# A change to a kernel

A Trainium2 kernel in raw Bass. Each change is traced through the code before it is run; then its result is given, and at the end why.

## The inputs

From the reference program:

~~~python
D_MODEL = 1024
BATCH = 1
SEQ = 512
DEPTH = 1
CHUNK = 64
EPS = 1e-6
NEG_INF = -1e30
CONV_CH = 512
CONV_K = 31
N_Q_HEADS = 8
N_KV_HEADS = 2
HEAD_DIM = 64
Q_GROUP = N_Q_HEADS // N_KV_HEADS
ATTN_WIDTH = N_Q_HEADS * HEAD_DIM
KV_WIDTH = N_KV_HEADS * HEAD_DIM
WINDOW = 128
WINDOW_CHUNKS = WINDOW // CHUNK
BAND = WINDOW_CHUNKS * CHUNK
N_BRANCH = 2
OFF_CONV = 0
OFF_Q = OFF_CONV + 2 * CONV_CH
OFF_K = OFF_Q + ATTN_WIDTH
OFF_V = OFF_K + KV_WIDTH
OFF_GATE = OFF_V + KV_WIDTH
IN_COLS = OFF_GATE + N_BRANCH * D_MODEL
PEER_HEADS = 8
PEER_NKEYS = 128
PEER_N = PEER_NKEYS * PEER_NKEYS
PEER_QDIM = 256
PEER_HALF = PEER_QDIM // 2
PEER_TOPK = 16
PEER_BLOCK = 128
N_MOD = 6
kernel_name = "hybrid_conv_swa_peer_block"
_drawn_inputs = setup_inputs
def setup_inputs(seed: int = 0) -> dict:
    key = jax.random.key(seed)
    ks = jax.random.split(key, 24)
    f32 = jnp.float32
    nrm = lambda k, shape, sc: jax.random.normal(k, shape, f32) * sc
    return {
        "x": nrm(ks[0], (BATCH, SEQ, D_MODEL), 1.0),
        "c": nrm(ks[1], (BATCH, D_MODEL), 1.0),
        "w_ada": nrm(ks[2], (DEPTH, D_MODEL, N_MOD * D_MODEL), D_MODEL ** -0.5),
        "b_ada": nrm(ks[3], (DEPTH, N_MOD * D_MODEL), 0.02),
        "g_norm1": 1.0 + nrm(ks[4], (DEPTH, D_MODEL), 0.02),
        "w_in": nrm(ks[5], (DEPTH, D_MODEL, IN_COLS), D_MODEL ** -0.5),
        "w_dw": nrm(ks[6], (DEPTH, CONV_K, CONV_CH), CONV_K ** -0.5),
        "b_dw": nrm(ks[7], (DEPTH, CONV_CH), 0.02),
        "ln_g": 1.0 + nrm(ks[8], (DEPTH, CONV_CH), 0.02),
        "ln_b": nrm(ks[9], (DEPTH, CONV_CH), 0.02),
        "w_conv_out": nrm(ks[10], (DEPTH, CONV_CH, D_MODEL), CONV_CH ** -0.5),
        "w_attn_out": nrm(ks[11], (DEPTH, ATTN_WIDTH, D_MODEL), ATTN_WIDTH ** -0.5),
        "attn_sinks": nrm(ks[12], (DEPTH, N_Q_HEADS), 0.5),
        "w_out": nrm(ks[13], (DEPTH, D_MODEL, D_MODEL), D_MODEL ** -0.5),
        "g_norm2": 1.0 + nrm(ks[14], (DEPTH, D_MODEL), 0.02),
        "w_pq": nrm(ks[15], (DEPTH, D_MODEL, PEER_HEADS * PEER_QDIM), D_MODEL ** -0.5),
        "sub_keys": nrm(ks[16], (DEPTH, PEER_HEADS, 2, PEER_NKEYS, PEER_HALF), PEER_HALF ** -0.5),
        "peer_u": nrm(ks[17], (DEPTH, PEER_N, D_MODEL), D_MODEL ** -0.5),
        "peer_v": nrm(ks[18], (DEPTH, PEER_N, D_MODEL), PEER_TOPK ** -0.5),
        "g_final": 1.0 + nrm(ks[19], (D_MODEL,), 0.02),
    }
def setup_inputs(seed=0):
    import zlib
    import numpy as np
    out = dict(_drawn_inputs(seed))
    spreads = {}
    factors = {'b_ada': 2.745,
     'g_norm1': 5.462,
     'b_dw': 6.081,
     'ln_g': 27.589,
     'ln_b': 27.118,
     'attn_sinks': 8.0,
     'g_norm2': 16.569,
     'g_final': 7.839}
    for name, (base, spread) in spreads.items():
        noise = np.random.default_rng([zlib.crc32(name.encode()), seed]).standard_normal(out[name].shape)
        drawn = base * np.exp(spread * noise) if base else spread * noise
        out[name] = jnp.asarray(drawn.astype(out[name].dtype))
    for name, factor in factors.items():
        out[name] = (out[name] * factor).astype(out[name].dtype)
    return out
~~~

## The kernel

This version passes the check below. Parts that the changes do not touch are left out, as marked.

~~~python
import math
import numpy as np
import concourse.bass as bass
from concourse import mybir
from contextlib import ExitStack
P = 128
D = 1024
T = 512
KT = D // P
TB = T // P
CT = 4
TAPS = 31
HEADS = 8
HD = 64
PAIRS = HEADS // 2
KEYS = 256
PH = 8
NK = 128
TOPK = 16
# ... lines 20 to 26 stand in the diff
EPS = 1e-6
DB = TB - 1
DT = DB * P
XT = NK
HT = 32
PIECES = DT // HT
PRING = 2
EVERY = 4
EARLY = XT // EVERY
GAP = 10
KEPT = 5
# ... lines 38 to 43 stand in the diff
TURNS = XT // BODY
P_CONV, P_QKV, P_GATE, P_PROJ, P_WOUT, P_PQ, STREAM = 0, 4, 7, 15, 19, 23, 31
FRONT = 2 * P_PROJ
# ... lines 47 to 60 left out
N_LIST = N_PQ + 2 * PH
BANKS = 4
def build(nc, stream, wada, skT, xT, cols, rows, biasd, identd, puT, pu, pv, gmat, hsave, out):
    f32, f32r, i32, u32 = mybir.dt.float32, mybir.dt.float32r, mybir.dt.int32, mybir.dt.uint32
    ALU, ACT, AX = mybir.AluOpType, mybir.ActivationFunctionType, mybir.AxisListType
    NEG = -3.0e38
    with ExitStack() as ctx:
        def sb(name, shape, dt=f32):
            return ctx.enter_context(nc.sbuf_tensor(name, shape, dt))
        def sem(name):
            return ctx.enter_context(nc.semaphore(name))
# ... lines 72 to 78 left out
        alo = place.enter_context(nc.sbuf_tensor("alo", [P, KT, T], f32r))
        ahi = place.enter_context(nc.sbuf_tensor("ahi", [P, KT, T], f32r))
        whi01 = place.enter_context(nc.sbuf_tensor("whi01", [P, 2, D], f32r))
        place.close()
        big = sb("big", [P, 22 * D])
        wring = big[:, 0:8 * D].rearrange("p (s j k c) -> p s j k c", s=4, j=2, k=KT)
        hT = big[:, 8 * D:12 * D].rearrange("p (k t) -> p k t", k=KT)
        nT = big[:, 12 * D:16 * D].rearrange("p (k t) -> p k t", k=KT)
        mid = big[:, 16 * D:22 * D]
        low = sb("low", [P, 4 * D])
# ... lines 89 to 91 left out
        colv = sb("colv", [P, 208])
        rowv = sb("rowv", [P, HEADS + D])
        ident = sb("ident", [P, P])
# ... lines 95 to 99 left out
        stats = sb("stats", [P, 2 * T])
        std, rstd = stats[:, 0:T], stats[:, T:2 * T]
        nsink = sb("nsink", [P, HEADS])
        attnT = sb("attnT", [P, PAIRS, T])
# ... lines 104 to 108 left out
        ptsb = sb("ptsb", [P, 2, 4, P])
        att = sb("att", [P, 8 * T])
        vT = att[:, 0:T]
        vtok = att[:, 5 * T:6 * T].rearrange("p (b d) -> p b d", b=TB)
        sq = att[:, 6 * T:8 * T].rearrange("p (a t) -> p a t", a=2)
        ssb = att[:, 0:2 * T].rearrange("p (r e k) -> p r e k", r=2, e=2)
        pexp = att[:, 2 * T:4 * T].rearrange("p (r e k) -> p r e k", r=2, e=2)
        nmx = sb("nmx", [P, 2, 2])
        mx = sb("mx", [P, 2, 2])
        rs = sb("rs", [P, 2, 2])
# ... lines 119 to 125 stand in the diff
        gsum = sb("gsum", [P, TB * PH])
        iotan = sb("iotan", [P, NK])
        zeros = sb("zeros", [P, P])
        ssum = sb("ssum", [P, TB])
        sstd = sb("sstd", [P, TB])
        srstd = sb("srstd", [P, TB])
# ... lines 132 to 149 left out
        late_ring = [sg[:, :, :].rearrange("p a t -> p (a t)"), qT[:, 0:2, :].rearrange("p a t -> p (a t)"),
                     low[:, 2 * D:3 * D], low[:, 3 * D:4 * D]]
        def taken(i):
            return sum(1 for c in range(i + 1) if c not in DIRECT)
# ... lines 154 to 157 left out
        def ada_count(i):
            return 16 * SLOT[:i + 1].count(SLOT[i])
        def ada_before(i):
# ... lines 161 to 167 stand in the diff
        b_dw, ln_g, ln_b = colv[:, 64:68], colv[:, 68:72], colv[:, 72:76]
        w_dw = colv[:, 76:76 + CT * TAPS].rearrange("p (m k) -> p m k", m=CT)
        ccol = colv[:, 200:208]
# ... lines 171 to 178 left out
        hot = low[:, 0:2 * D].rearrange("p (s b k a) -> p s b k a", s=2, b=TB, k=TOPK)
        A4 = attnT[:, :, :].rearrange("p m (b h k) -> p m b h k", h=PH, k=TOPK)
        bests, gw, isel, jsel = (A4[:, q] for q in range(4))
        eight = lambda o: att[:, o:o + TB * 2 * TOPK]
# ... lines 183 to 185 left out
        best, pos, seg, low4, sh, mask, c15 = (
            att[:, 768 + q * 64:768 + (q + 1) * 64].rearrange("p (b k) -> p b k", b=TB) for q in range(7))
        vidx, pos, seg, low4, sh, mask, c15 = (a.bitcast(u32) for a in (vidx, pos, seg, low4, sh, mask, c15))
# ... lines 189 to 195 stand in the diff
        piece = big[:, 2 * D:10 * D].rearrange("p (a i t) -> p a i t", a=PRING, i=NK)
        ohj = low[:, 0:2 * D].rearrange("p (s j) -> p s j", j=NK)
        ohi = low[:, 2 * D:4 * D].rearrange("p (s j) -> p s j", j=NK)
        lists = att[:, 0:3 * DT].rearrange("p (q t) -> p q t", q=3)
        ugap = [big[:, q * D:(q + 1) * D] for q in GPLACE]
        aside = att[:, 1216:1216 + (GAP - KEPT) * DT].rearrange("p (n t) -> p n t", n=GAP - KEPT)
        uraw = big[:, 0:2 * D].rearrange("p (s f) -> p s f", s=2)
# ... lines 203 to 210 stand in the diff
        u_row = [row[:, q, :] for q in range(4)] + [low[:, q * D:(q + 1) * D] for q in range(4)]
        v_row = [row[:, q, :] for q in range(4)] + [big[:, (10 + q) * D:(11 + q) * D] for q in range(4)]
        graw = att[:, 0:8 * DT].rearrange("p (s h a t) -> p s h a t", s=2, h=PIECES, a=4)
        gel = att[:, 8 * DT:10 * DT].rearrange("p (s t) -> p s t", s=2)
        ps = ctx.enter_context(nc.psum_tensor("ps", [P, 8, 512], f32))
# ... lines 216 to 257 left out
        merged = sem("merged")
        attn_projected, attn_merged = sem("attn_projected"), sem("attn_merged")
        sc_done, sc_ready, sc_free = sem("sc_done"), sem("sc_ready"), sem("sc_free")
# ... lines 261 to 267 stand in the diff
        side_done, side_free = sem("side_done"), sem("side_free")
        h_saved, h_here = [sem(f"h_saved{e}") for e in range(2)], sem("h_here")
        u_here, v_here, g_here = ([sem(f"{w}_here{e}") for e in range(2)] for w in "uvg")
        ugap_here = [sem(f"ugap_here{q}") for q in range(8)]
        early_moved, ulo_early = sem("early_moved"), sem("ulo_early")
        uhi_ready, ulo_ready, vhi_ready, vlo_ready = (sem(f"{w}_ready") for w in ("uhi", "ulo", "vhi", "vlo"))
        u_done, v_done = sem("u_done"), sem("v_done")
        gel_ready, a_ready, ahi_ready, alo_ready = (sem(f"{w}_ready") for w in ("gel", "a", "ahi", "alo"))
        idx_ready = sem("idx_ready")
        g_last = sem("g_last")
        slot_copied, pool_turn = sem("slot_copied"), sem("pool_turn")
# ... lines 279 to 286 stand in the diff
            eng.wait_ge(bank_free[n % BANKS], n // BANKS + 1)
        block = ctx.enter_context(nc.Block())
        @block.sync
        def _(sp):
            sp.dma_start(colv[:, :], cols).then_inc(small_here, 16)
# ... lines 292 to 306 left out
            for i in range(2 * KT):
                load_ada(i)
                if i == 0:
                    sp.dma_start(ident[:, :], identd).then_inc(ident_here, 16)
# ... lines 311 to 343 left out
            def load_u(n, e):
                sp.dma_start(uraw[:, e, :], puT[bass.ds(n, 1), :, :].rearrange("a p f -> (a p) f")
                             ).then_inc(u_here[e], 16)
            for n in range(GAP):
                if n < 6:
                    sp.wait_ge(pair_begun, STREAM + 2 + n // 2)
                else:
                    sp.wait_ge(u_done, max(q for q in range(n) if GPLACE[q] == GPLACE[n]) + 1 + 2)
                sp.dma_start(ugap[n], puT[n, :, :]).then_inc(ugap_here[GPLACE[n]], 16)
# ... lines 353 to 365 stand in the diff
                    if rest_after(n) == j:
                        sp.wait_ge(ulo_early, n - GAP + 1)
                        load_u(n + 2, n % 2)
                if p % 8 == 7:
                    k = p // 8
                    sp.wait_ge(g_taken, j + 1 + 4)
                    sp.dma_start(gmat[k:k + 1, :, :].rearrange("a p f -> (a p) f"),
                                 piece[:, k % PRING, :, :].rearrange("p i t -> p (i t)")
# ... lines 374 to 385 stand in the diff
                                     ).then_inc(v_here[e], 16)
            def load_v(g, e):
                sp.wait_ge(vlo_ready, g * BODY + 2 * e + 2)
                sp.dma_start(vraw[:, e % 2, :, :],
                             pv[bass.ds((g * BODY + 2 * e) * P, 2 * P), :].rearrange("(a p) f -> p a f", p=P)
# ... lines 391 to 405 stand in the diff
                        load_v(g, e)
                    for _ in range(1 if e % 2 else 2):
                        if not (last and i >= LATE - 2):
# ... lines 409 to 411 left out
            sp.wait_ge(ulo_early, EARLY - GAP + 1)
# ... lines 413 to 417 left out
            sp.wait_ge(alo_ready, EVERY * (-(-8 * D // DT)) + 3)
# ... lines 419 to 425 left out
        def _(pool):
            nc.gpsimd.memset(ones[:, :], 1.0).then_inc(consts, 1)
            nc.gpsimd.memset(zeros[:, :], 0.0).then_inc(consts, 1)
# ... lines 429 to 438 left out
            def select_half(h, e, half, done):
# ... lines 440 to 445 left out
                dst = (isel, jsel)[half]
# ... lines 447 to 462 left out
            with pool.Fori(0, PH // 2 - 1) as h2:
                for e in range(2):
                    select(h2 * 2 + e, e, h2 * (2 * STEPS) + e * STEPS)
            select(PH - 2, 0, (PH - 2) * STEPS)
            def fetch(table, places, it, r0, first=False):
                for half in range(2):
                    if not first or half:
                        pool.wait_ge(row_used, it * (2 * DOTS) + (r0 + half * DOTS - ROWBUF + 1))
                    nc.gpsimd.tensor_copy(islot[:, half, :], eidx[:, bass.ds(it * (2 * DOTS) + half * DOTS, DOTS)]
# ... lines 472 to 474 left out
                    for s in range(DOTS):
# ... lines 476 to 478 left out
                            nc.gpsimd.sem_inc(pool_turn, 1)
                        nc.gpsimd.indirect_dma_start(
# ... lines 481 to 490 stand in the diff
                fetch(pu, u_row, it, 0)
            pool.wait_ge(alo_ready, EVERY * (-(-4 * D // DT)) + 3)
            with pool.Fori(0, NROWS // (2 * DOTS)) as it:
                fetch(pv, v_row, it, NROWS)
        @block.tensor
        def _(pe):
# ... lines 497 to 500 left out
            def column_sum(o, sq0, k, count):
                pe.wait_ge(sq_ready, sq0 + k + 1)
                mm = nc.tensor.matmul(o, ones[:, :], sq[:, (sq0 + k) % 2, :], start=(k == 0), stop=(k == count - 1))
                mm.then_inc(sq_used if k < count - 1 else tile_done, 1)
            def column_sums(n, sq0, count):
                o = bank(n)
                for k in range(count):
                    column_sum(o, sq0, k, count)
# ... lines 509 to 714 left out
            def hidden(n, e, early=False):
                if not early:
                    pe.wait_ge(ulo_ready, n - (EARLY - 1))
                else:
                    pe.wait_ge(ulo_early, n - GAP + 1)
                pe.wait_ge(gel_ready, n + 1)
                for k in range(KT):
                    hi, lo = (Us[:, e, w, k * P:(k + 1) * P] for w in range(2))
                    for a, b in ((hi, 0), (hi, 1), (lo, 0)):
                        mm = nc.tensor.matmul(ps[:, 6 + e, XTOK:DT], a, xs[:, b, k, XTOK:DT],
                                              start=(k == 0 and a is hi and b == 0), stop=(k == KT - 1 and a is lo))
                mm.then_inc(u_done, 1)
            def hidden_gap(n):
                pe.wait_ge(ugap_here[GPLACE[n]], 16 * GPLACE[:n + 1].count(GPLACE[n]))
                pe.wait_ge(gel_ready, n + 1)
                mm = product(ps[:, gap_bank[n], XTOK:DT], lambda k: ugap[n][:, k * P:(k + 1) * P],
                             lambda k: nT[:, k, P + XTOK:T])
                mm.then_inc(u_done, 1)
            def clear(e):
                nc.tensor.matmul(ps[:, e, 0:XTOK], zeros[:, :], ones[:, 0:XTOK], start=True, stop=True)
            clear(0)
            clear(1)
            for n in range(GAP - 1):
                if n == 2:
                    pe.wait_ge(xlo_ready, KT)
                    pe.wait_ge(side_free, 2 * TB + 4)
# ... lines 741 to 749 stand in the diff
            for q, src in enumerate((gw, jsel, isel)):
                if q == 0:
                    pe.wait_ge(gate_in, 1)
                else:
                    pe.wait_ge(list_in, q)
                o = bank(N_LIST + q)
                for b in range(DB):
                    mm = nc.tensor.transpose(o[:, b * P:(b + 1) * P],
                                             src[:, b + 1, :, :].rearrange("p h k -> p (h k)"), ident[:, :])
                mm.then_inc(tile_done, 1)
            hidden_gap(GAP - 1)
# ... lines 761 to 797 left out
            def dense_turn(g, last=False, first=False):
                for d in range(BODY):
                    nxt = d + 1
                    if nxt % EVERY != EVERY - 1 and not (last and nxt == BODY):
                        i = nxt - nxt // EVERY
# ... lines 803 to 811 stand in the diff
                    else:
                        output(g * BODY + d, d % 2, first and d == 0)
            hidden(EARLY, 0, True)
# ... lines 815 to 820 left out
        def _(act):
# ... lines 822 to 824 left out
            def squares(src, n0, used, count, need):
                for k in range(count):
# ... lines 827 to 829 left out
                    f(sq[:, (n0 + k) % 2, :], src(k), ACT.Square).then_inc(sq_ready, 1)
# ... lines 831 to 843 left out
            def w_round(j):
# ... lines 845 to 850 left out
                f(whi[j % HIS], wring[:, p % 4, j % 2, :, :].rearrange("p k c -> p (k c)"), ACT.Copy).then_inc(whi_ready, 1)
# ... lines 852 to 862 left out
            for j in range(2 * P_GATE):
# ... lines 864 to 871 left out
                else:
                    c = j - 2 * CT
                    dst = vT if c == 0 else kT[:, :] if c == 1 else qT[:, c - 2, :]
# ... lines 875 to 879 left out
                    if c == 2:
                        act.wait_ge(vtok_done, 1)
                        f(vtok[:, :, :].rearrange("p b d -> p (b d)"), PT_B, ACT.Copy).then_inc(vtok_ready, 1)
                w_round(j + HIS)
            def att_evac(a):
# ... lines 885 to 888 left out
                f(view(ptsb[:, a % 2, :, :].rearrange("p c q -> p (c q)")), view(PT_B), ACT.Copy).then_inc(pt_ready, 1)
# ... lines 890 to 893 left out
            def gate_evac(a):
                act.wait_ge(gate_done, a + 1)
                f(gates[:, a, :], ps[:, 4 + a % 2, :], ACT.Copy).then_inc(gate_taken, 1)
# ... lines 897 to 933 left out
            for m in range(CT):
                act.wait_ge(yn_ready, m + 1)
                f(y[:, m, :], y[:, m, :], ACT.Silu, scale=ln_g[:, m:m + 1], bias=ln_b[:, m:m + 1]).then_inc(silu_ready, 1)
# ... lines 937 to 945 left out
            for k in range(KT):
# ... lines 947 to 950 left out
                f(mparts[:, 0, k, :], gates[:, k, :], ACT.Copy).then_inc(merged_hi, 1)
# ... lines 952 to 964 left out
            for k in range(KT):
                act.wait_ge(n_ready, k + 1)
                f(xs[:, 0, k, :], nT[:, k, P:T], ACT.Copy).then_inc(xhi_ready, 1)
            for half in range(2):
                act.wait_ge(side_done, half + 1)
                f(g2row[:, half * T:(half + 1) * T], ps[:, 6 + half, :], ACT.Copy).then_inc(side_free, 1)
# ... lines 971 to 974 left out
            def round_u(n, e, g):
                act.wait_ge(u_here[e], g * 16 + 16)
                act.wait_ge(u_done, n + 1)
                f(Us[:, e, 0, :], uraw[:, e, :], ACT.Copy).then_inc(uhi_ready, 1)
            def two_heads(h2, last=False):
                h = h2 * 2
                for e in range(2):
                    for half in range(2):
                        n0 = N_PQ + 2 * e + half
                        act.wait_ge(tile_done, h * 2 + n0 + 1)
                        f(qh[:, e, half, :], ps[:, n0 % BANKS, :], ACT.Copy).then_inc(bank_free[n0 % BANKS], 1)
                    act.wait_ge(sc_done, h + e + 1)
                    act.wait_ge(sc_free, h + e + 1)
                    for c in range(2):
                        i = f(sc[:, e, 4 * c:4 * c + 4, :].rearrange("p r n -> p (r n)"), ps[:, 4 + c, :], ACT.Copy)
# ... lines 990 to 992 left out
                    f(n_tok[:, e * T:(e + 1) * T], ps[:, 6 + e, :], ACT.Copy).then_inc(side_free, 1)
                    act.wait_ge(side_free, h + e + 3)
                    act.dma_start(hsave[:, bass.ds((h + e) * T, T)], n_tok[:, e * T:(e + 1) * T]).then_inc(h_saved[e], 16)
            with act.Fori(0, PH // 2 - 1) as h2:
# ... lines 997 to 999 left out
            nc.scalar.sem_inc(gel_ready, 2)
            nc.scalar.sem_inc(uhi_ready, GAP)
            for e in range(2):
                nc.scalar.sem_inc(u_here[e], 16 * ((GAP + 1 - e) // 2))
            two_heads(PH // 2 - 1, True)
            for half in range(2):
# ... lines 1006 to 1018 stand in the diff
                if n == GAP - 1:
                    for q in (0, 2):
                        i = N_LIST + q
                        act.wait_ge(tile_done, i + 1)
                        f(lists[:, 2 - q, :], ps[:, i % BANKS, 0:DT], ACT.Copy).then_inc(bank_free[i % BANKS], 1)
                gelu_early(n)
# ... lines 1025 to 1045 stand in the diff
                        gelu_early(n)
# ... lines 1047 to 1052 stand in the diff
            nc.scalar.sem_inc(v_done, 2)
            nc.scalar.sem_inc(vlo_ready, 4)
            nc.scalar.sem_inc(a_ready, 8)
            def deviation(b):
# ... lines 1057 to 1059 left out
                f(sstd[:, b:b + 1], ssum[:, b:b + 1], ACT.Sqrt, bias=eps[:, 0:1], scale=1.0 / D).then_inc(y_std, 1)
            def dense_turn(g, last=False, weigh=False):
                for d in range(BODY):
                    o = g * BODY + d
                    nxt = d + 1
                    if nxt % EVERY != EVERY - 1 and not (last and nxt == BODY):
                        i = nxt - nxt // EVERY
                        round_u(g * LATE + (EARLY + i), i % 2, g * (LATE // 2) + (EARLY + i) // 2)
                    if d % EVERY != EVERY - 1:
# ... lines 1069 to 1072 left out
                        f(gel[:, i % 2, :], ps[:, 6 + i % 2, 0:DT], ACT.Gelu).then_inc(gel_ready, 1)
                    act.wait_ge(v_here[d // 2 % 2], g * (BODY * 4) + (d // 4 + 1) * 16)
# ... lines 1075 to 1078 left out
                    f(Vl[:, 0, :] if last and d == BODY - 1 else Vs[:, d % 2, 0, :], vraw[:, d // 2 % 2, d % 2, :], ACT.Copy).then_inc(vhi_ready, 1)
# ... lines 1080 to 1084 left out
                    f(Al[:, 0, :] if last and d == BODY - 1 else As[:, d % 2, 0, :], act_t, ACT.Copy).then_inc(ahi_ready, 1)
                    if last and d == BODY - 2:
                        deviation(0)
                    if weigh and d == UB % BODY:
                        act.wait_ge(row_used, NROWS)
                        f(dots[:, :], dots[:, :], ACT.Gelu).then_inc(gelu_ready, 1)
# ... lines 1091 to 1099 left out
        def _(dve):
            v = nc.vector
            count = [0]
            def step(ins):
                count[0] += 1
                ins.then_inc(dve_step, 1)
            def settled():
                dve.wait_ge(dve_step, count[0])
            def scale_rows(stage, between=None):
# ... lines 1109 to 1112 left out
                for k in range(KT):
# ... lines 1114 to 1117 left out
                    v.tensor_tensor(nT[:, k, :], hT[:, k, :], rstd, ALU.mult).then_inc(scaled, 1)
# ... lines 1119 to 1139 left out
            def n1_rest(k, at):
                dve.wait_ge(dve_step, at)
                v.tensor_tensor(alo[:, k, :], nT[:, k, :], ahi[:, k, :].bitcast(f32), ALU.subtract).then_inc(n1lo_ready, 1)
# ... lines 1143 to 1180 left out
            def first_coefficients():
# ... lines 1182 to 1184 left out
                v.scalar_tensor_tensor(coef[:, 0, :], mod[:, KT:2 * KT], 1.0, g1, ALU.add, ALU.mult).then_inc(mod_ready, 1)
# ... lines 1186 to 1217 left out
            for a in range(TB * PAIRS):
# ... lines 1219 to 1227 left out
                v.tensor_tensor(ssb[:, a % 2, :, c0:KEYS], S[:, :, c0:KEYS], bias[:, 2 * m:2 * m + 2, c0:KEYS],
                                ALU.add).then_inc(s_biased, 1)
# ... lines 1230 to 1232 left out
                v.scalar_tensor_tensor(nmx[:, a % 2, :], mx[:, a % 2, :], -1.0, nsink[:, 2 * m:2 * m + 2],
                                       ALU.mult, ALU.min).then_inc(nmx_ready, 1)
# ... lines 1235 to 1250 left out
            for k in range(1, CT):
                if k > 1:
                    dve.wait_ge(y_summed, k - 1)
                v.tensor_tensor(rstd, y[:, 0, :] if k == 1 else rstd, y[:, k, :], ALU.add).then_inc(y_summed, 1)
            def sum_ln(k):
# ... lines 1256 to 1258 left out
                v.tensor_tensor(std, sq[:, 0, :] if k == 1 else std, sq[:, k % 2, :], ALU.add).then_inc(lsum_ready, 1)
# ... lines 1260 to 1276 left out
            for m in range(CT):
                v.tensor_tensor(y[:, m, :], y[:, m, :], rstd, ALU.mult).then_inc(yn_ready, 1)
# ... lines 1279 to 1291 left out
            for d in range(KT):
# ... lines 1293 to 1300 left out
                v.tensor_tensor(gates[:, d, :], gates[:, d, :], gates[:, KT + d, :], ALU.add).then_inc(merged, 1)
# ... lines 1302 to 1309 left out
            def sum_square(k):
# ... lines 1311 to 1313 left out
                v.tensor_tensor(std, sq[:, 0, :] if k == 1 else std, sq[:, k % 2, :], ALU.add).then_inc(sum_ready, 1)
            dve.wait_ge(mod_ready, 2)
            for d in range(KT):
                n = N_WOUT + d
                dve.wait_ge(tile_done, n + 1)
                v.scalar_tensor_tensor(hT[:, d, :], ps[:, n % BANKS, :], mod[:, 2 * KT + d:2 * KT + d + 1], hT[:, d, :],
                                       ALU.mult, ALU.add).then_inc(bank_free[n % BANKS], 1)
# ... lines 1321 to 1453 left out
            dve.wait_ge(pos_ready, PH)
            for half in range(2):
                step(v.tensor_tensor(hot[:, half], hot[:, half], vidf[1][:, :, half, :].unsqueeze(2)
                                     .broadcast_to([P, TB, TOPK, TOPK]), ALU.mult))
            hot_at = count[0]
            dve.wait_ge(sm_exp, 1)
            gv = gw.rearrange("p b h k -> p (b h) k")
            step(v.tensor_reduce(gsum[:, :], gv, axis=AX.X, op=ALU.add))
            settled()
            step(v.reciprocal(gsum[:, :], gsum[:, :]))
            settled()
            v.tensor_tensor(gv, gv, gsum[:, :].unsqueeze(2).broadcast_to([P, TB * PH, TOPK]), ALU.mult
                            ).then_inc(gate_in, 1)
            dve.wait_ge(dve_step, hot_at)
            dve.wait_ge(sel_free, PH)
            for half, dst in ((1, jsel), (0, isel)):
                v.tensor_reduce(dst[:, :, PH - 1, :], hot[:, half], axis=AX.X, op=ALU.add).then_inc(list_in, 1)
            dve.wait_ge(list_in, 2)
            v.scalar_tensor_tensor(eidx[:, XTOK:NROWS], isel[:, 0, :, :].rearrange("p h k -> p (h k)"), float(NK),
                                   jsel[:, 0, :, :].rearrange("p h k -> p (h k)"), ALU.mult, ALU.add
                                   ).then_inc(idx_ready, 1)
            v.scalar_tensor_tensor(eidx1, isel[:, 1, :, :].rearrange("p h k -> p (h k)"), float(NK),
# ... lines 1476 to 1482 stand in the diff
            def rest_early(n):
                dve.wait_ge(uhi_ready, n + 1)
                v.tensor_tensor(Us[:, n % 2, 1, :], uraw[:, n % 2, :], Us[:, n % 2, 0, :].bitcast(f32), ALU.subtract
                                ).then_inc(ulo_early, 1)
            for j in range(BUILT):
                c, i = j % 4, j + SKIP
                dve.wait_ge(oh_used, j + 1 + 8)
                v.tensor_tensor(ohj[:, 4 * c:4 * c + 4, :], iotan[:, :].unsqueeze(1).broadcast_to([P, 4, NK]),
                                lists[:, 1, 4 * i:4 * i + 4].unsqueeze(2).broadcast_to([P, 4, NK]), ALU.is_equal)
# ... lines 1492 to 1494 left out
                for t in range(4):
                    tok = 4 * i + t
                    mm = v.tensor_scalar(ohi[:, 4 * c + t, :], iotan[:, :], lists[:, 0, tok:tok + 1],
                                         lists[:, 2, tok:tok + 1], ALU.is_equal, ALU.mult)
                mm.then_inc(oh_ready, 1)
                for n in range(GAP, EARLY):
# ... lines 1501 to 1508 left out
            def weigh(g, d):
                o, a = g * BODY + d, d % 2
                if d % EVERY == EVERY - 1:
                    act_t = early[:, bass.ds(g * (BODY // EVERY) + d // EVERY, 1), :].rearrange("p a t -> p (a t)")
                else:
                    i = d - d // EVERY
                    dve.wait_ge(gel_ready, g * LATE + (EARLY + i + 1 + 2))
                    act_t = gel[:, i % 2, :]
                dve.wait_ge(g_here[(d // 4 + 1) % 2], g * 32 + (d // 8 + 1) * 16)
                ga = act_t.rearrange("p (h t) -> p h t", h=PIECES)
                v.tensor_tensor(ga, ga, graw[:, (d // 4 + 1) % 2, :, d % 4, :], ALU.mult).then_inc(a_ready, 1)
# ... lines 1520 to 1524 left out
                v.tensor_tensor(A[:, 1, :], act_t, A[:, 0, :].bitcast(f32), ALU.subtract).then_inc(alo_ready, 1)
            def row_wait(r):
# ... lines 1527 to 1555 stand in the diff
                i.then_inc(row_used, 1)
            def residual(b):
                if b >= 1:
                    dve.wait_ge(v_done, XT + b)
                src = acc[:, 0, :] if b == 0 else ps[:, 2 * b - 2:2 * b, :].rearrange("p h d -> p (h d)")
                if b == 0:
                    settled()
                step(v.tensor_tensor(yout[:, b, :], src, g2row, ALU.mult))
                settled()
                v.tensor_tensor(yout[:, b, :], yout[:, b, :], h_tok[:, b, :], ALU.add).then_inc(y_sum, 1)
            def norm(b):
                dve.wait_ge(y_std, b + 1)
                step(v.reciprocal(srstd[:, b:b + 1], sstd[:, b:b + 1]))
                settled()
                v.scalar_tensor_tensor(yout[:, b, :], yout[:, b, :], srstd[:, b:b + 1], gfin, ALU.mult, ALU.mult
                                       ).then_inc(y_out, 1)
            for g in range(TURNS):
                for d in range(BODY):
# ... lines 1574 to 1586 left out
                    if o == XT - 5:
                        dve.wait_ge(row_used, 2 * NROWS)
# ... lines 1589 to 1611 left out
def kernel(x, c, w_ada, b_ada, g_norm1, w_in, w_dw, b_dw, ln_g, ln_b, w_conv_out, w_attn_out, attn_sinks, w_out,
# ... lines 1613 to 1643 left out
    gmat = nc.dram_tensor("gmat", (PIECES, P, NK * HT), _mybir.dt.float32, kind="Internal").ap()
# ... lines 1645 to 1648 left out
~~~

## The check

Each version is built for the chip and then run in the instruction-level simulator with its race detector on. The run must end, and the outputs must be finite and agree with the reference within bounds. A version can fail by a data race, a semaphore race, a deadlock, NaN or inf, wrong values, a read of memory that it has not written, or a refusal by the build. The simulator fills memory that was never written with NaN and refuses most reads of bytes that still belong to an earlier tile. The race detector takes semaphore waits and drains, with what follows from them, as order. Queue order serves between TensorE's matmuls and transposes, except in the row-tile case below; on another engine it does not order a compute instruction's write after an earlier compute instruction's read, whatever the distance. It also counts as data races, when nothing orders them, two engines on one PSUM bank and 32-partition quadrant, reads included; two matmuls from different row tiles of one tiling mode into one bank and quadrant; and two Pool instructions in which different Q7 cores both read or both write the same 16 partitions, the cores being counted from each operand's start partition. A wait on an engine's compute instruction covers its earlier compute instructions. Most reads of SBUF or PSUM bytes last written under another tensor's name are refused, padding included.

## Change 1, to the kernel above

~~~diff
--- before.py
+++ after.py
@@ -20,7 +20,9 @@
 SLOTS = PH * TOPK
 ROWBUF = 8
 DOTS = 8
-XTOK = 16
+EXT = 16
+NEXT = 2
+XTOK = EXT * NEXT
 NROWS = XTOK + SLOTS
 UB = 60
 VE = 122
@@ -38,6 +40,7 @@
 GPLACE = (6, 7, 0, 1, 2, 3, 6, 7, 2, 3)
 GROUPS = DT // 4
 SKIP = XTOK // 4
+FIRST = SKIP // 8
 BUILT = GROUPS - SKIP
 BODY = 16
 LATE = BODY - BODY // EVERY
@@ -119,7 +122,7 @@
         es = sb("es", [P, 2, 2])
         den = sb("den", [P, 2, 2])
         rden = sb("rden", [P, 2, 2])
-        dots = sb("dots", [P, NROWS])
+        dots = colv[:, 0:NROWS]
         act_w = sb("act_w", [P, NROWS])
         islot = sb("islot", [P, 2, DOTS], i32)
         eidx = sb("eidx", [P, NROWS], i32)
@@ -161,7 +164,8 @@
             return max([c for c in range(i) if SLOT[c] == SLOT[i]], default=-1)
         xs = sb("xs", [P, 2, KT, DT], f32r)
         As = sb("As", [P, 2, 2, DT], f32r)
-        nrep = low[:, 2 * D:3 * D].rearrange("p (k c) -> p k c", k=KT)
+        nrep = [low[:, (2 + q) * D:(3 + q) * D].rearrange("p (k c) -> p k c", k=KT) for q in range(NEXT)]
+        spread_at = big[:, 4 * D:6 * D].rearrange("p (q d) -> p q d", q=NEXT)
         Us = sb("Us", [P, 2, 2, D], f32r)
         Vs = sb("Vs", [P, 2, 2, D], f32r)
         b_ada, g1, g2 = colv[:, 0:48], colv[:, 48:56], colv[:, 56:64]
@@ -189,7 +193,7 @@
         diag = sq[:, :, :].rearrange("p a (q c) -> p (a q) c", c=P)
         h_tok = big[:, 14 * D:18 * D].rearrange("p (b d) -> p b d", b=TB)
         n_tok = ptsb[:, :, :, :].rearrange("p a b c -> p (a b c)")
-        n_ext = attnT[:, 2:4, :].rearrange("p m t -> p (m t)")
+        n_exts = attnT[:, :, :].rearrange("p (q a) t -> p q (a t)", q=NEXT)
         eidx1 = att[:, 10 * DT:10 * DT + SLOTS].bitcast(i32)
         g2row = stats[:, :]
         early = big[:, 10 * D:10 * D + EARLY * DT].rearrange("p (n t) -> p n t", n=EARLY)
@@ -203,8 +207,8 @@
         vraw = big[:, 2 * D:6 * D].rearrange("p (s a f) -> p s a f", s=2, a=2)
         row = big[:, 6 * D:10 * D].rearrange("p (s f) -> p s f", f=D)
         acc = low[:, 0:2 * D].rearrange("p (a d) -> p a d", a=2)
-        acc_ext = low[:, 2 * D:3 * D]
-        gath = iotan[:, :]
+        acc_ext = [low[:, (2 + q) * D:(3 + q) * D] for q in range(NEXT)]
+        gath = [iotan[:, :], zeros[:, :]]
         yout = row
         Vl, Al = Us[:, 0, :, :], xs[:, 0, 0:2, :]
         gap_bank = [n if n < 2 else 6 + n % 2 for n in range(XT)]
@@ -261,7 +265,7 @@
         pos_ready, sel_free = sem("pos_ready"), sem("sel_free")
         pool_step = sem("pool_step")
         sm_in, sm_exp = sem("sm_in"), sem("sm_exp")
-        gate_in, list_in = sem("gate_in"), sem("list_in")
+        gate_in, gate_copied, list_in = sem("gate_in"), sem("gate_copied"), sem("list_in")
         xhi_ready, xlo_ready = sem("xhi_ready"), sem("xlo_ready")
         oh_ready, oh_used, g_taken = sem("oh_ready"), sem("oh_used"), sem("g_taken")
         piece_out = [sem(f"piece_out{k}") for k in range(PRING)]
@@ -279,8 +283,10 @@
         row_here = [sem(f"row_here{b}") for b in range(ROWBUF)]
         row_used = sem("row_used")
         gelu_ready = sem("gelu_ready")
-        spread_ready, spread_done, ext_ready, ext_here = sem("spread_ready"), sem("spread_done"), sem("ext_ready"), sem("ext_here")
+        spread_ready, spread_done, spread_free, ext_ready, ext_here = sem("spread_ready"), sem("spread_done"), sem("spread_free"), sem("ext_ready"), sem("ext_here")
         y_sum, y_sq, y_std, y_out = sem("y_sum"), sem("y_sq"), sem("y_std"), sem("y_out")
+        def stored(k):
+            return 16 * sum(1 for q in range(FIRST, k) if q % PRING == k % PRING)
         def rest_after(n):
             return (n - GAP) * BUILT // (EARLY + 1 - GAP) + 1
         def freed(eng, n):
@@ -353,13 +359,6 @@
             sp.wait_ge(u_done, 4 + 2)
             for n in range(GAP, GAP + 2):
                 load_u(n, n % 2)
-            sp.wait_ge(gate_in, 1)
-            for h in range(PH):
-                sp.dma_start(act_w[h * XTOK:(h + 1) * XTOK, 0:TOPK], gw[0:XTOK, 1, h, :]).then_inc(ext_here, 16)
-            sp.wait_ge(idx_ready, 2)
-            for h in range(PH):
-                sp.dma_start(eidx[h * XTOK:(h + 1) * XTOK, 0:TOPK], eidx1[0:XTOK, h * TOPK:(h + 1) * TOPK]
-                             ).then_inc(ext_here, 16)
             for j in range(BUILT):
                 p = j + SKIP
                 for n in range(GAP, EARLY):
@@ -374,12 +373,12 @@
                                  ).then_inc(piece_out[k % PRING], 16)
                 if p == GROUPS - 10:
                     for k in range(PRING):
-                        sp.wait_ge(piece_out[k], 16 * (PIECES // PRING - 1))
+                        sp.wait_ge(piece_out[k], stored(PIECES - PRING + k))
                     sp.wait_ge(early_moved, 1)
-                    sp.dma_start(graw[:, 1, 0:PIECES - 2, :, :].rearrange("p h a t -> p h (a t)"),
-                                 gmat[0:PIECES - 2, :, 0:4 * HT].rearrange("h p f -> p h f")).then_inc(g_here[1], 16)
+                    sp.dma_start(graw[:, 1, FIRST:PIECES - 2, :, :].rearrange("p h a t -> p h (a t)"),
+                                 gmat[FIRST:PIECES - 2, :, 0:4 * HT].rearrange("h p f -> p h f")).then_inc(g_here[1], 16)
                 if p == GROUPS - 5:
-                    sp.wait_ge(piece_out[0], 16 * (PIECES // PRING))
+                    sp.wait_ge(piece_out[0], stored(PIECES))
                     sp.wait_ge(g_last, 1)
                     for e in range(2):
                         sp.dma_start(vraw[:, e, :, :], pv[2 * e * P:(2 * e + 2) * P, :].rearrange("(a p) f -> p a f", p=P)
@@ -391,15 +390,15 @@
                              ).then_inc(v_here[e % 2], 16)
             def load_g(g, q):
                 sp.wait_ge(a_ready, g * BODY + 4 * q + 4)
-                sp.dma_start(graw[:, (q + 1) % 2, :, :, :].rearrange("p h a t -> p h (a t)"),
-                             gmat[:, :, bass.ds((g * BODY + 4 * q) * HT, 4 * HT)].rearrange("h p f -> p h f")
+                sp.dma_start(graw[:, (q + 1) % 2, FIRST:PIECES, :, :].rearrange("p h a t -> p h (a t)"),
+                             gmat[FIRST:PIECES, :, bass.ds((g * BODY + 4 * q) * HT, 4 * HT)].rearrange("h p f -> p h f")
                              ).then_inc(g_here[(q + 1) % 2], 16)
             def load_turn(g, last=False, first=False):
                 i = 0
                 for e in range(BODY // 2):
                     if first and e == 2:
                         for k in range(PRING):
-                            sp.wait_ge(piece_out[k], 16 * (PIECES // PRING))
+                            sp.wait_ge(piece_out[k], stored(PIECES + k))
                     if e % 2 == 0 and not (first and e == 0):
                         load_g(g, e // 2)
                     if not (first and e < 2):
@@ -481,10 +480,16 @@
                             out=places[r % ROWBUF], out_offset=None, in_=table,
                             in_offset=bass.IndirectOffsetOnAxis(ap=islot[:, half, s:s + 1], axis=0)
                             ).then_inc(row_here[r % ROWBUF], 16)
-            pool.wait_ge(idx_ready, 1)
-            pool.wait_ge(ext_here, 16 * 2 * PH)
+            for copied, ready, count, src, dst in ((0, gate_in, 1, gw[:, 1, :, :].rearrange("p h k -> p (h k)"), act_w),
+                                                   (1, idx_ready, 2, eidx1, eidx)):
+                pool.wait_ge(ready, count)
+                for q in range(NEXT):
+                    for h in range(PH):
+                        nc.gpsimd.dma_start(dst[h * EXT:(h + 1) * EXT, q * TOPK:(q + 1) * TOPK],
+                                            src[q * EXT:(q + 1) * EXT, h * TOPK:(h + 1) * TOPK]).then_inc(ext_here, 16)
+            pool.wait_ge(ext_here, 16 * 2 * PH * NEXT)
             for k in range(PRING):
-                pool.wait_ge(piece_out[k], 16 * (PIECES // PRING))
+                pool.wait_ge(piece_out[k], stored(PIECES + k))
             pool.wait_ge(g_last, 2)
             fetch(pu, u_row, 0, 0, True)
             with pool.Fori(1, NROWS // (2 * DOTS)) as it:
@@ -741,9 +746,13 @@
                     clear(6)
                     clear(7)
                     pe.wait_ge(sc_ready, PH + 1)
-                    pe.wait_ge(spread_ready, 1)
+                if n in (2, 4):
+                    q = n // 2 - 1
+                    pe.wait_ge(spread_ready, NEXT)
+                    if q:
+                        pe.wait_ge(spread_free, q)
                     for k in range(KT):
-                        mm = nc.tensor.matmul(ps[:, 4 + k // 4, k % 4 * P:(k % 4 + 1) * P], nrep[:, k, :], ident[:, :],
+                        mm = nc.tensor.matmul(ps[:, 4 + k // 4, k % 4 * P:(k % 4 + 1) * P], nrep[q][:, k, :], ident[:, :],
                                               start=True, stop=True)
                     mm.then_inc(spread_done, 1)
                 hidden_gap(n)
@@ -803,9 +812,10 @@
                         hidden(g * LATE + (EARLY + i), i % 2)
                     if last and d == 2:
                         pe.wait_ge(row_used, NROWS + XTOK)
-                        for half in range(2):
-                            nc.tensor.matmul(ps[:, half, :], gath, acc_ext[:, half * T:(half + 1) * T],
-                                             start=False, stop=False)
+                        for q in range(NEXT):
+                            for half in range(2):
+                                nc.tensor.matmul(ps[:, half, :], gath[q], acc_ext[q][:, half * T:(half + 1) * T],
+                                                 start=False, stop=False)
                     if last and d >= BODY - 2:
                         if d == BODY - 1:
                             last_two()
@@ -1006,13 +1016,19 @@
                 act.wait_ge(side_done, 3 + 2 * TB + half)
                 act.wait_ge(h_saved[half], 16 * (TB + 1))
                 f(n_tok[:, half * T:(half + 1) * T], ps[:, 6 + half, :], ACT.Copy).then_inc(side_free, 1)
-            f(nrep.rearrange("p k (h t) -> p k h t", h=PH),
-              nT[:, :, P:P + XTOK].unsqueeze(2).broadcast_to([P, KT, PH, XTOK]), ACT.Copy).then_inc(spread_ready, 1)
+            for q in range(NEXT):
+                f(nrep[q].rearrange("p k (h t) -> p k h t", h=PH),
+                  nT[:, :, P + q * EXT:P + (q + 1) * EXT].unsqueeze(2).broadcast_to([P, KT, PH, EXT]), ACT.Copy
+                  ).then_inc(spread_ready, 1)
             def gelu_early(n):
                 act.wait_ge(u_done, n + 1 + 2)
                 f(aside[:, n - KEPT, :] if KEPT <= n < GAP else early[:, n, :], ps[:, gap_bank[n], 0:DT], ACT.Gelu
                   ).then_inc(gel_ready, 1)
             for n in range(GAP):
+                if n in (3, 5):
+                    q = n // 2 - 1
+                    act.wait_ge(spread_done, q + 1)
+                    f(spread_at[:, q, :], ps[:, 4:6, :].rearrange("p a c -> p (a c)"), ACT.Copy).then_inc(spread_free, 1)
                 if n == GAP - 3:
                     act.wait_ge(sm_in, 1)
                     f(gw[:, :, :, :], gw[:, :, :, :], ACT.Exp).then_inc(sm_exp, 1)
@@ -1025,21 +1041,24 @@
                 if n + 2 >= GAP:
                     round_u(n + 2, n % 2, (n + 2) // 2)
             nc.scalar.sem_inc(g_taken, 4)
-            act.wait_ge(idx_ready, 2)
-            act.wait_ge(spread_done, 1)
-            f(n_ext, ps[:, 4:6, :].rearrange("p a c -> p (a c)"), ACT.Copy).then_inc(ext_ready, 1)
             for j in range(BUILT):
                 i = j + SKIP
                 c, k = j % 4, i // 8
-                if i % 8 == 0 and k >= PRING:
-                    act.wait_ge(piece_out[k % PRING], 16 * (k // PRING))
+                if i % 8 == 0 and k >= FIRST + PRING:
+                    act.wait_ge(piece_out[k % PRING], stored(k))
                 act.wait_ge(oh_used, j + 1 + 12)
                 f(piece[:, k % PRING, :, i % 8 * 4:i % 8 * 4 + 4].rearrange("p i t -> p t i"),
                   ps[:, c, :].rearrange("p (t i) -> p t i", t=4), ACT.Copy).then_inc(g_taken, 1)
                 if i == GROUPS - 9:
                     act.wait_ge(g_taken, j + 1 + 4)
                     f(graw[:, 1, PIECES - 2, :, :], piece[:, (PIECES - 2) % PRING, 0:4, :], ACT.Copy).then_inc(g_last, 1)
-                if i == 8:
+                if j == 4:
+                    act.wait_ge(idx_ready, 2)
+                    act.wait_ge(gate_copied, 1)
+                    act.wait_ge(ext_here, 16 * PH * NEXT)
+                    for q in range(NEXT):
+                        f(n_exts[:, q, :], spread_at[:, q, :], ACT.Copy).then_inc(ext_ready, 1)
+                if j == 2:
                     f(early[:, KEPT:GAP, :], aside, ACT.Copy).then_inc(early_moved, 1)
                 for n in range(GAP, EARLY):
                     if rest_after(n) == j:
@@ -1047,6 +1066,8 @@
                         if n >= GAP + 1:
                             round_u(n + 1, (n + 1) % 2, (n + 1) // 2)
             act.wait_ge(g_taken, BUILT + 4)
+            f(graw[:, :, 0:FIRST, :, :].rearrange("p s h a t -> p s (h a t)"),
+              zeros[:, :].unsqueeze(1).broadcast_to([P, 2, P]), ACT.Copy)
             f(graw[:, 1, PIECES - 1, :, :], piece[:, (PIECES - 1) % PRING, 0:4, :], ACT.Copy).then_inc(g_last, 1)
             nc.scalar.sem_inc(ulo_ready, 1)
             nc.scalar.sem_inc(alo_ready, 3)
@@ -1476,7 +1497,7 @@
                                    jsel[:, 1, :, :].rearrange("p h k -> p (h k)"), ALU.mult, ALU.add
                                    ).then_inc(idx_ready, 1)
             dve.wait_ge(gate_in, 1)
-            step(v.tensor_copy(act_w[:, XTOK:NROWS], gw[:, 0, :, :].rearrange("p h k -> p (h k)")))
+            v.tensor_copy(act_w[:, XTOK:NROWS], gw[:, 0, :, :].rearrange("p h k -> p (h k)")).then_inc(gate_copied, 1)
             dve.wait_ge(tile_done, N_LIST + 2)
             v.tensor_copy(lists[:, 1, :], ps[:, (N_LIST + 1) % BANKS, 0:DT]).then_inc(bank_free[(N_LIST + 1) % BANKS], 1)
             freed(dve, N_LIST + 1)
@@ -1527,29 +1548,32 @@
                 dve.wait_ge(row_here[r % ROWBUF], 16 * (r // ROWBUF + 1))
             def dot(r):
                 if r == 0:
-                    dve.wait_ge(ext_ready, 1)
+                    dve.wait_ge(ext_ready, NEXT)
                 row_wait(r)
                 v.tensor_tensor_reduce(out=u_row[r % ROWBUF], in0=u_row[r % ROWBUF],
-                                       in1=n_ext if r < XTOK else n_tok, scale=1.0, scalar=0.0,
+                                       in1=n_exts[:, r // EXT, :] if r < XTOK else n_tok, scale=1.0, scalar=0.0,
                                        op0=ALU.mult, op1=ALU.add, accum_out=dots[:, r:r + 1]).then_inc(row_used, 1)
             def row_weights():
                 step(v.memset(acc[:, 0, :], 0.0))
                 step(v.memset(acc[:, 1, :], 0.0))
-                step(v.memset(gath, 0.0))
+                for q in range(NEXT):
+                    step(v.memset(gath[q], 0.0))
                 settled()
-                step(v.tensor_reduce(gath[:, 0:XTOK], ident[:, :].rearrange("p (h t) -> p t h", h=PH), axis=AX.X, op=ALU.add))
+                for q in range(NEXT):
+                    step(v.tensor_reduce(gath[q][:, q * EXT:(q + 1) * EXT], ident[:, :].rearrange("p (h t) -> p t h", h=PH),
+                                         axis=AX.X, op=ALU.add))
                 dve.wait_ge(gelu_ready, 1)
-                dve.wait_ge(ext_here, 16 * 2 * PH)
+                dve.wait_ge(ext_here, 16 * 2 * PH * NEXT)
                 step(v.tensor_tensor(act_w[:, :], act_w[:, :], dots[:, :], ALU.mult))
                 settled()
             def add_row(r):
                 row_wait(NROWS + r)
                 src, w = v_row[r % ROWBUF], act_w[:, r:r + 1]
-                if r == 0:
-                    i = v.tensor_scalar(acc_ext, src, w, None, ALU.mult)
+                if r < XTOK and r % EXT == 0:
+                    i = v.tensor_scalar(acc_ext[r // EXT], src, w, None, ALU.mult)
                 elif r < XTOK:
                     dve.wait_ge(row_used, NROWS + r)
-                    i = v.scalar_tensor_tensor(acc_ext, src, w, acc_ext, ALU.mult, ALU.add)
+                    i = v.scalar_tensor_tensor(acc_ext[r // EXT], src, w, acc_ext[r // EXT], ALU.mult, ALU.add)
                 else:
                     dve.wait_ge(row_used, NROWS + r - 1)
                     i = v.scalar_tensor_tensor(acc[:, r % 2, :], src, w, acc[:, r % 2, :], ALU.mult, ALU.add)
~~~

### Trace

1. Hunks in order.
- Constants: `EXT = 16`, `NEXT = 2`, so XTOK is 32, NROWS 160, SKIP 8, `FIRST` 1, BUILT 88.
- `dots` becomes colv[:, 0:160].
- `nrep` is two tiles in low 2D:4D. `spread_at` is in big 4D:6D.
- `n_exts` covers all of attnT. `acc_ext` and `gath` become pairs (low 2D:4D; iotan and zeros).
- Semaphores `gate_copied` and `spread_free` are new. `stored(k)` gives the piece_out targets.
- SP loses the act_w/eidx copies. Its piece waits and graw loads start at FIRST.
- Pool takes the copies: 16 for act_w, 16 for eidx, all incrementing `ext_here`.
- PE builds the spread at n 2 and 4 and adds two gath products.
- ACT writes nrep twice, evacuates at n 3 and 5, writes n_exts at j 4, and zeroes piece 0 of graw.
- DVE signals `gate_copied`, then uses the doubled rows.

2. Space. NROWS goes from 144 to 160. act_w and eidx each grow by 64 bytes per partition, and the separate dots tensor of 576 bytes is gone. The named growth is more than offset.

3. Do the `stored` counts fit? PIECES is 12. stored(10) counts 2,4,6,8 and gives 64; stored(11) counts 1,3,5,7,9 and gives 80. stored(12) is 80 and stored(13) is 96. At p 86 pieces 1 to 9 have been sent, which is 4 even and 5 odd. At p 91 piece 10 has also been sent, so 80 on piece_out[0] is exact. ACT at k = 3 waits for stored(3) = 16, which is piece 1 leaving slot 1. The last, k = 11, waits for 80. These counts agree.

4. Who fills graw for the skipped piece? ACT writes `graw[:, :, 0:FIRST, :, :]` from zeros, 128 values for each slot, and the next ACT copy increments `g_last`. Both sides have shape [P, 2, 128]. The lists bytes under slot 0 were last read by DVE before its last oh_ready. PE's products and ACT's wait on `g_taken` at BUILT + 4 follow. Nothing is left unwritten.

5. dots on colv. Columns 0:160 held b_ada, g1, g2, the norm vectors and w_dw, all parameters of earlier stages. The first dot comes after `ext_ready` and row 0. Every column gets an `accum_out` before `row_used` reaches NROWS and ACT applies Gelu. The tensor name is the same one. The pacing of the rows in the turn loop is left out.

6. spread_at at its first write. ugap places are 0 to 3, 6 and 7, so 4D:6D is never a ugap. It was wring slot 2, whose last pair is 30. ACT waits `spread_done` at 1, a PE matmul issued after that pair's products, which covers those reads. At n = 4 PE overwrites banks 4 and 5 after `spread_free` 1, which the evacuation at n = 3 gives; the n = 5 copy waits `spread_done` 2. This hand-off closes.

7. nrep in low 2D:4D against ohi. DVE writes ohi from j = 0 with oh_used already high. It first waited `tile_done` at N_LIST + 2, and PE issues that transpose after the spread at n = 4. Its reads of both nreps are covered. Other users of low 3D:4D just before the ACT write lie in left-out lines.

8. n_exts over attnT. Block 0 is bests, block 1 gw, 2 isel, 3 jsel, each 512 columns. So `n_exts[:, 0, :]` writes over gw and needs every read of gw finished. PE's transposes are covered by ACT's waits on tile_done for N_LIST and N_LIST + 2 at n = GAP-1. DVE's copy is covered by `act.wait_ge(gate_copied, 1)`. The isel and jsel reads for the indices are covered by `idx_ready` 2. There remain the 16 Pool DMAs that read gw[:, 1].

9. For those the guard is `act.wait_ge(ext_here, 16 * PH * NEXT)`, which is 256. Pool's order is: wait gate_in 1; 16 DMAs out of gw, each +16; wait `idx_ready` 2; 16 DMAs out of eidx1, each +16, on the same `ext_here`. Is there a wait on ext_here between the two groups? The only Pool wait is `pool.wait_ge(ext_here, 16 * 2 * PH * NEXT)`, 512, after both groups.

10. Could idx_ready hold the second group back until the first lands? DVE issues the gate_in increment, the reductions, then the two idx_ready increments. None of the printed instructions among them waits on ext_here. So up to 32 DMAs can be in flight. Suppose the wait counts 15 gw copies, giving 240, and one eidx copy: the value is 256 and the wait is met with one gw copy not counted. Partial counts mix as well.

11. Does one Pool queue put them in order? The Trainium skill's DMA page says that DMAs through the same engine and queue are not ordered in completion. It also says that when two in-flight DMAs share one semaphore, an intermediate count can be filled by the later one. Only the full total of 512 is unambiguous, and before the change only the total was awaited. Here ACT's 256 can be met by different increments. The following write to gw columns would then be unordered with a DMA read of them.

12. spread_at again, at reuse. ACT reads it at j = 4, after that trip's g_taken increment. ACT writes piece slot 0, which includes 4D:6D, from i = 16, j = 8, with no piece_out wait as k = 2. Queue order on ACT does not order that write after the read. The link would be PE's g_taken wait or the uhi_ready path through DVE; both placements are left out. If PE asks only for j + 1, it reaches the copy of j = 4 and not the n_exts copies behind it. This stays a possible second fault.

13. PE's end products use gath[q] and acc_ext[q] after `row_used` NROWS + XTOK. In zeros, the memset by DVE comes after ACT's use through g_last 2, Pool and row_here. Column sets 0:16 and 16:32 are disjoint between the two gaths. acc_ext restarts at r 0 and 16. These are legal fp32 operands.

14. Ranking. The mixed wait at j = 4 stands in the printed lines on any schedule and comes before the piece write at j = 8. No cycle of waits or wrong value was found. The forecast is a semaphore race on `ext_here`, whose consequence would be a data race on gw.

Verdict before the run: it fails with a semaphore race (chance of passing: 15 in 100).

### Result

The version failed with a data race.

~~~text
RaceCondition: Single-core race (core 0)
READ(att) without proper synchronization with prior op WRITE(att) which is Activation instruction #315, but this READ is only synchronized with Activation instructions through #314.
Prior Instruction I-6820 : ACT Activation wait:S[u_done]>=12 out=[dt.float32@att_set+2752:[[4096, 128], [1, 384]]] in=[dt.float32@ps_set+3584:[[4096, 128], [1, 384]], 0, 1, 0] func=ActivationFunctionType.Gelu  update:S[gel_ready]++1
Current Instruction I-6833 : ACT Activation out=[dt.float32@big_set+12160:[[22528, 128], [1, 1920]]] in=[dt.float32@att_set+1216:[[4096, 128], [1, 1920]], 0, 1, 0] func=ActivationFunctionType.Copy  update:S[early_moved]++1
~~~

## Trying a fix

No step found this pair. I-6820 is `gelu_early(9)`: `u_done` 12 = 9+1+2, output at att 1216+4*384 = 2752. I-6833 copies the whole of `aside`, but ACT is known finished only through #314. `gelu_early(9)` is #315. Moving the copy from `i == 8` (j 4 before) to `j == 2` set it off: at j 4 PE's product likely waited for a bank freed by the copy of j 0. The repair needs a completion wait; `g_taken` at j+1+4 ends with ACT's copy of that trip and covers every earlier ACT instruction. The same slip threatens step 12's rewrite of `spread_at` at i 16, where a wait on `ext_ready` serves. Separately, the mixed 256 of steps 9 to 11 needs Pool to await its first group.

~~~diff
--- before.py
+++ after.py
@@ -484,4 +484,6 @@
                                                    (1, idx_ready, 2, eidx1, eidx)):
                 pool.wait_ge(ready, count)
+                if copied:
+                    pool.wait_ge(ext_here, 16 * PH * NEXT)
                 for q in range(NEXT):
                     for h in range(PH):
@@ -1045,4 +1047,6 @@
                 i = j + SKIP
                 c, k = j % 4, i // 8
+                if i == 8 * PRING:
+                    act.wait_ge(ext_ready, NEXT)
                 if i % 8 == 0 and k >= FIRST + PRING:
                     act.wait_ge(piece_out[k % PRING], stored(k))
@@ -1060,4 +1064,5 @@
                         f(n_exts[:, q, :], spread_at[:, q, :], ACT.Copy).then_inc(ext_ready, 1)
                 if j == 2:
+                    act.wait_ge(g_taken, j + 1 + 4)
                     f(early[:, KEPT:GAP, :], aside, ACT.Copy).then_inc(early_moved, 1)
                 for n in range(GAP, EARLY):
~~~

At j 2 `g_taken` reaches 7 only with that trip's copy, so all of `aside` is written. `ext_ready` 2 stands behind both reads of `spread_at`. With 256 awaited on Pool, every eidx increment follows all act_w increments, so ACT's 256 is unambiguous. The waits name work already issued, so no cycle arises, and no space is added. The pacing of 160 rows and other users of `zeros` remain in left-out lines; passing is likelier than not. Chance of passing: 77 in 100.

The patched version passed the check.

The passing run confirms that the race on `aside` is gone; it was not run on a chip. The `g_taken` wait cures it. It covers more than this pair needs: `round_u(11)`, three piece copies and `gelu_early(10)` as well. Pool's wait gives up the overlap of the two copy groups. That wait and the one on `ext_ready` were never tested alone, and the bank wait in the cause is a guess at left-out lines.

## Why change 1 failed

The deciding rule is the check's: only waits and drains, with what follows from them, order a read after a write; ScalarE queue order does not.

A chip would probably not be harmed (not run): other ScalarE work runs between, and the Trainium skill's VectorE page reports one intervening op removing the stale read there, no guarantee for ScalarE.

The trace in hindsight. No step visited the place. Step 1 went over the ACT hunk but omitted the move of `if i == 8` to `if j == 2`, and no later step asked which wait covers `aside`. Step 14 then ranked the wait at j = 4 as first and forecast a semaphore race, although the moved read comes two trips earlier and is a data race. Printed lines sufficed for suspicion: `nc.scalar.sem_inc(g_taken, 4)` seeds the first four trips, and before j = 2 no printed ACT wait names `gel_ready`. Even the `gel_ready` wait in `hidden(GAP)`, 11, counts 2 seeded and nine Gelus, so it stops at n = 8.

Steps 9 to 11 hold up by the code as a separate fault, though no run showed it: 15 · 16 + 16 = 256. An increment that a wait does not count is safe when ordered after the wait or after the counted ones, and the eidx increments were ordered after neither. In the patched version they follow Pool's wait for the first group. Step 12's open suspicion about `spread_at` is closed there by the wait on `ext_ready` at j = 8; whether it was a fault was not tested.

To carry over. When a change moves a read to an earlier place, such as an earlier trip of a ring loop, recount which completed instructions the waits before it reach, with seeded counts taken off. Under this check a read of an engine's own earlier output, on ScalarE as here or on any other engine but TensorE, needs a wait or a drain, or an order that follows from one through other engines.
